# A change to a kernel

A Trainium2 kernel in raw Bass. Each change is traced through the code before it is run; then its result is given, and at the end why.

## The inputs

From the reference program:

~~~python
D_MODEL = 1024
BATCH = 1
SEQ = 1024
DEPTH = 1
DEC_BATCH = 8
DEC_SEQ = 4
PAST_LEN = 2048
PAGE_SIZE = 128
EXPAND = 2
D_MIX = EXPAND * D_MODEL
D_ATTN = D_MIX // 2
D_CONV = D_MIX - D_ATTN
HEAD_DIM = 64
N_HEADS = D_ATTN // HEAD_DIM
N_KV = 2
HPG = N_HEADS // N_KV
D_KV = N_KV * HEAD_DIM
BLK = 64
N_SEL = 16
WINDOW = 512
CMP_HID = 2 * HEAD_DIM
CONV_W = 3
N_BUCKETS = 32
MAX_DIST = 128
Q_BLOCK = 128
EPS = 1e-6
NEG = -1e30
PROJ_SIZES = (D_ATTN, D_KV, D_KV, D_KV, D_KV, D_KV, D_KV, 3 * N_HEADS, D_CONV, D_CONV, D_CONV, D_MIX)
D_IN = sum(PROJ_SIZES)
kernel_name = "hymba_nsa_shortconv_adaln_step"
_drawn_inputs = setup_inputs
def setup_inputs(seed: int = 0) -> dict:
    key = jax.random.key(seed)
    ks = jax.random.split(key, 32)
    n_pages = PAST_LEN // PAGE_SIZE
    n_used = DEC_BATCH * n_pages
    n_pool = n_used + n_used // 4
    win_buf = min(WINDOW, PAST_LEN)
    def nrm(k, shape, s=1.0):
        return s * jax.random.normal(k, shape, jnp.float32)
    page_table = jax.random.permutation(ks[0], n_pool)[:n_used].reshape(DEC_BATCH, n_pages).astype(jnp.int32)
    kv_page = (DEPTH, n_pool, PAGE_SIZE, N_KV, HEAD_DIM)
    kv_win = (DEPTH, DEC_BATCH, win_buf, N_KV, HEAD_DIM)
    return {
        "x_prompt": nrm(ks[1], (BATCH, SEQ, D_MODEL)),
        "x_sample": nrm(ks[2], (DEC_BATCH, DEC_SEQ, D_MODEL)),
        "cache_k_cmp": nrm(ks[3], kv_page),
        "cache_v_cmp": nrm(ks[4], kv_page),
        "cache_k_slc": nrm(ks[5], kv_page),
        "cache_v_slc": nrm(ks[6], kv_page),
        "cache_k_win": nrm(ks[7], kv_win),
        "cache_v_win": nrm(ks[8], kv_win),
        "state_conv": nrm(ks[9], (DEPTH, DEC_BATCH, CONV_W - 1, D_CONV)),
        "page_table": page_table,
        "c_prompt": nrm(ks[10], (BATCH, D_MODEL)),
        "c_sample": nrm(ks[11], (DEC_BATCH, D_MODEL)),
        "ada_w": nrm(ks[12], (DEPTH, D_MODEL, 3 * D_MODEL), 0.5 * D_MODEL ** -0.5),
        "ada_b": nrm(ks[13], (DEPTH, 3 * D_MODEL), 0.02),
        "norm_g": 1.0 + nrm(ks[14], (DEPTH, D_MODEL), 0.02),
        "w_in": nrm(ks[15], (DEPTH, D_MODEL, D_IN), D_MODEL ** -0.5),
        "cmp_pe_k": nrm(ks[16], (DEPTH, BLK, HEAD_DIM), 0.1),
        "cmp_w1_k": nrm(ks[17], (DEPTH, BLK * HEAD_DIM, CMP_HID), (BLK * HEAD_DIM) ** -0.5),
        "cmp_w2_k": nrm(ks[18], (DEPTH, CMP_HID, HEAD_DIM), CMP_HID ** -0.5),
        "cmp_pe_v": nrm(ks[19], (DEPTH, BLK, HEAD_DIM), 0.1),
        "cmp_w1_v": nrm(ks[20], (DEPTH, BLK * HEAD_DIM, CMP_HID), (BLK * HEAD_DIM) ** -0.5),
        "cmp_w2_v": nrm(ks[21], (DEPTH, CMP_HID, HEAD_DIM), CMP_HID ** -0.5),
        "conv_w": nrm(ks[22], (DEPTH, CONV_W, D_CONV), 0.5),
        "w_out": nrm(ks[23], (DEPTH, D_MIX, D_MODEL), D_MIX ** -0.5),
        "rel_bias": nrm(ks[24], (N_BUCKETS, N_HEADS), 0.5),
        "final_g": 1.0 + nrm(ks[25], (D_MODEL,), 0.02),
    }
def setup_inputs(seed=0):
    import zlib
    import numpy as np
    out = dict(_drawn_inputs(seed))
    spreads = {}
    factors = {'cache_k_cmp': 4.714,
     'cache_v_cmp': 3.38,
     'cache_k_slc': 7.066,
     'cache_v_slc': 6.008,
     'cmp_pe_k': 8.0,
     'cmp_pe_v': 8.0,
     'rel_bias': 3.376,
     'final_g': 2.803}
    for name, (base, spread) in spreads.items():
        noise = np.random.default_rng([zlib.crc32(name.encode()), seed]).standard_normal(out[name].shape)
        drawn = base * np.exp(spread * noise) if base else spread * noise
        out[name] = __import__('jax').numpy.asarray(drawn.astype(out[name].dtype))
    for name, factor in factors.items():
        out[name] = (out[name] * factor).astype(out[name].dtype)
    return out
~~~

## The kernel

This version passes the check below. Parts that the changes do not touch are left out, as marked.

~~~python
from contextlib import ExitStack
import concourse.bass as bass
from concourse import mybir
ALU = mybir.AluOpType
ACT = mybir.ActivationFunctionType
AX = mybir.AxisListType
F32 = mybir.dt.float32
F32R = mybir.dt.float32r
I32 = mybir.dt.int32
P = 128
D = 1024
S = 1024
NB, TS = 8, 4
# ... lines 14 to 16 left out
NTT = S // P + 1
CH = TOK // 3
PAST, PAGE, WIN, BLK = 2048, 128, 512, 64
NH, NG, HD = 16, 2, 64
HPG = NH // NG
DKV = NG * HD
NPT = 16
NPB = S // BLK
NSB = PAST // BLK
# ... lines 26 to 32 left out
C_KC, C_VC, C_KS, C_VS, C_KW, C_VW, C_G = (i * DKV for i in range(7))
CC, HC, BC, ZC, ZA, QQ = range(6)
# ... lines 35 to 41 stand in the diff
          final_g, k_ident, k_stack2, k_group, k_before, k_row, k_cmpd, k_edge, k_wedge, k_any,
          y_prompt, y_sample, p_kc, p_vc, p_ks, p_vs, p_kw, p_vw, p_cv,
# ... lines 44 to 47 left out
    def sb(name, shape, dt=F32, cx=None):
        return (cx or ctx).enter_context(nc.sbuf_tensor(name, shape, dt))
    def sem(name):
        return ctx.enter_context(nc.semaphore(name))
# ... lines 52 to 54 left out
        return bass.AP(ap.tensor, off, [list(x) for x in dims])
    def f32(ap):
        return ap.bitcast(F32)
    with ctx:
        PS = ctx.enter_context(nc.psum_tensor("PS", [P, 8, 512], F32))
# ... lines 60 to 65 left out
        ident = sb("ident", [P, P])
        gate = sb("gate", [9, D])
        qs = sb("qs", [P, 8, SAMP])
        vcol = sb("vcol", [P, 8, 29])
# ... lines 70 to 75 stand in the diff
        pgs = sb("pgs", [P, NB], I32)
        sg = sb("sg", [P, NTT, 3 * NH])
        kcs = sb("kcs", [P, NB * NSB])
        vcs = sb("vcs", [NSB, NB, DKV])
        kcp = sb("kcp", [P, NG, 2 * NPB], F32R)
        vcp = sb("vcp", [P, NG, P], F32R)
# ... lines 82 to 103 left out
        ssq = sb("ssq", [P, NTT], cx=c0)
        ms = sb("ms", [P, NTT], cx=c0)
        rms = sb("rms", [P, NTT], cx=c0)
# ... lines 107 to 129 left out
        tailr = sb("tailr", [18, D], cx=c2)
# ... lines 131 to 140 stand in the diff
        c4 = ExitStack()
        ksh, ksl, kwh, kwl = (sb(n, [P, NG, S], F32R, c4) for n in ("ksh", "ksl", "kwh", "kwl"))
        vsx, vwx = (sb(n, [P, 8, NG, P], F32R, c4) for n in ("vsx", "vwx"))
        near = sb("near", [P, NH, 2 * P], F32R, c4)
        edge = sb("edge", [P, P], cx=c4)
        edger = sb("edger", [P, P], F32R, c4)
# ... lines 147 to 155 stand in the diff
        rrec = sb("rrec", [P, 3, 8], cx=c4)
        rg = sb("rg", [P, 3, 8], cx=c4)
        qb = [sb(f"qb{i}", [P, 4, P], F32R, c4) for i in range(4)]
        pth = [sb(f"pth{i}", [P, 512], F32R, c4) for i in range(2)]
        ptl = [sb(f"ptl{i}", [P, 512], F32R, c4) for i in range(2)]
# ... lines 161 to 166 stand in the diff
        grp = sb("grp", [P, P], cx=c5)
        before = sb("before", [P, NSB, NSB], cx=c5)
# ... lines 169 to 209 left out
        yf = sb("yf", [P, D], cx=c6)
        yo = sb("yo", [P, D], cx=c6)
        s6 = sb("s6", [P, 4], cx=c6)
        c6.close()
        const_ld, c_ld, row_st, rel_ld = sem("const_ld"), sem("c_ld"), sem("row_st"), sem("rel_ld")
        adaw_ld = [sem(f"adaw_ld{i}") for i in range(2)]
# ... lines 216 to 222 stand in the diff
        w_hi, w_lo, p2_mm = sem("w_hi"), sem("w_lo"), sem("p2_mm")
        p2_ev = [sem(f"p2_ev{i}") for i in range(2)]
        q_hi, y_rdy, tail_rdy, tail_t, tail_ev = (sem(n) for n in
            ("q_hi", "y_rdy", "tail_rdy", "tail_t", "tail_ev"))
        ych_st, zab_st, q_st = sem("ych_st"), sem("zab_st"), sem("q_st")
        tb_mm, tb_ev, tb_rel = sem("tb_mm"), sem("tb_ev"), sem("tb_rel")
# ... lines 229 to 237 stand in the diff
        s_mm, m_rdy, mc_rdy, e_done, ec_done, r_rdy, n_act, n_dve, t_mm, pt_hi, pt_lo, pv_mm, o_ev, r_mm, r_ev = (sem(n) for n in
            ("s_mm", "m_rdy", "mc_rdy", "e_done", "ec_done", "r_rdy", "n_act", "n_dve", "t_mm", "pt_hi", "pt_lo", "pv_mm", "o_ev", "r_mm", "r_ev"))
        q_ld = [sem(f"q_ld{i}") for i in range(4)]
        za_ld = [sem(f"za_ld{i}") for i in range(2)]
        mix_st = [sem(f"mix_st{i}") for i in range(2)]
        c5_ld, g_st, gr_ld = sem("c5_ld"), sem("g_st"), sem("gr_ld")
        kg_ld = [sem(f"kg_ld{i}") for i in range(2)]
        vg_ld = [sem(f"vg_ld{i}") for i in range(4)]
        kw_ld = [sem(f"kw_ld{i}") for i in range(2)]
        vw_ld = [sem(f"vw_ld{i}") for i in range(4)]
        q5_rdy, nbn_rdy, t5, ev5, s5c_mm, m5c, e5c, pn_rdy, imp_mm, s5_mm, s5_ev, m5, e5, p5, b5_rd, o5_mm, o5_cp, ot_t, mix5_rdy, mix5_st, kn_t, kn_ev = (
            sem(n) for n in ("q5_rdy nbn_rdy t5 ev5 s5c_mm m5c e5c pn_rdy imp_mm s5_mm s5_ev m5 e5 p5 b5_rd o5_mm o5_cp ot_t mix5_rdy mix5_st kn_t kn_ev".split()))
# ... lines 250 to 257 stand in the diff
            return u // 16, u // 8 % 2, u % 8
# ... lines 259 to 264 left out
        ON_ACT = {0: ACT_A, 1: ACT_B}
        tile0 = [0]
        for w in range(NI):
# ... lines 268 to 274 stand in the diff
                self.eng, self.s, self.n = eng, s, 0
# ... lines 276 to 294 left out
        def _(sp):
# ... lines 296 to 307 left out
            sp.wait_ge(kv_mm, 2 * NTT)
# ... lines 309 to 322 left out
            sp.wait_ge(tail_ev, 8)
# ... lines 324 to 348 stand in the diff
            def load_q(u):
# ... lines 350 to 433 left out
        def _(po):
# ... lines 435 to 449 left out
            for tt in range(NTT):
                if tt >= 2:
                    po.wait_ge(x_t, tt - 1)
                src = xp[:, tt, :] if tt < NTT - 1 else xs
                po.dma_start(xb[tt % 2][0:rows_of(tt), :], src).then_inc(x_ld[tt % 2], 16)
            po.wait_ge(tb_ev, 1)
            rv = rows[:, :]
            po.dma_start(rowd, bass.AP(rv.tensor, rv.offset, [list(rv.ap[0]), [0, P], [1, XW]])).then_inc(row_st, 16)
            po.wait_ge(kv_ev, 2 * NTT)
            for which, (dst, col, t0) in enumerate(((p_kc, C_KC, 0), (p_vc, C_VC, 0), (p_ks, C_KS, 0), (p_vs, C_VS, 0),
                                 (p_kw, C_KW, 4), (p_vw, C_VW, 4))):
                po.dma_start(dst.rearrange("l b (t p) g d -> p (l b t) (g d)", p=P), kvt[:, t0:8, col:col + DKV]).then_inc(kc_st if which < 2 else out_st, 16)
                nout[0] += 0 if which < 2 else 16
            for dst, col in ((s_kc, C_KC), (s_vc, C_VC), (s_ks, C_KS), (s_vs, C_VS)):
                po.dma_start(dst.rearrange("l b t g d -> (l b t) (g d)"), kvs[0:SAMP, col:col + DKV]).then_inc(out_st, 16)
                nout[0] += 16
            for dst, buf, col in ((s_kw, cache_k_win, C_KW), (s_vw, cache_v_win, C_VW)):
                po.dma_start(dst[0, :, 0:WIN - TS, :, :].rearrange("b t g d -> b (t g d)"),
                             buf[0, :, TS:WIN, :, :].rearrange("b t g d -> b (t g d)")).then_inc(out_st, 16)
                for b in range(NB):
# ... lines 470 to 475 stand in the diff
                po.wait_ge(p2_ev[0], 3 * j + 3)
                po.dma_start(zad[j], zab[:, :]).then_inc(zab_st, 16)
                po.wait_ge(p2_ev[1], 3 * j + 3)
                for g in range(2):
                    half = slice(64 * g, 64 * g + 64)
                    po.dma_start(f32(qst[8 * g + j, 0:64, :]), f32(qhi[half, 0:S])).then_inc(q_st, 16)
                    po.dma_start(f32(qst[8 * g + j, 64:128, :]), f32(qlo[half, 0:S])).then_inc(q_st, 16)
            po.wait_ge(tail_ev, 8)
            po.dma_start(p_cv.rearrange("l b r c -> (l b r) c"), tailr[0:2, :]).then_inc(tail_st, 16)
            po.dma_start(s_cv.rearrange("l b r c -> (l b r) c"), tailr[2:18, :]).then_inc(tail_st, 16)
# ... lines 486 to 489 left out
            po.wait_ge(row_st, 16)
# ... lines 491 to 507 stand in the diff
            po.wait_ge(sg_rdy, 2)
# ... lines 509 to 512 left out
            po.wait_ge(pv_mm, tile0[NI])
# ... lines 514 to 516 left out
            for b in range(NB):
# ... lines 518 to 521 left out
                po.indirect_dma_start(flat2(kb[b % 2]), None, ksrc, bass.IndirectOffsetOnAxis(idxs[:, b:b + 1], 0)).then_inc(kg_ld[b % 2], 16)
# ... lines 523 to 536 left out
        def _(pe):
# ... lines 538 to 609 left out
            def tails(j):
# ... lines 611 to 613 left out
                pe.transpose(PS[0:18, 6, 0:P], tail[:, :], ident[:, :]).then_inc(tail_t, 1)
# ... lines 615 to 620 left out
                pe.wait_ge(p2_ev[e], 24)
# ... lines 622 to 645 stand in the diff
                for m in range(32):
                    if m < 31:
# ... lines 648 to 668 stand in the diff
                for half in range(2):
                    for q in range(4):
                        ins = pe.transpose(PS[:, 2 * a + half, q * P:(q + 1) * P], kvt[:, 4 * half + q, col:col + DKV], ident[:, :])
                    ins.then_inc(kt_t, 1)
            pe.wait_ge(kt_hi, 4)
# ... lines 674 to 681 stand in the diff
                if h == 0:
                    pe.wait_ge(q_ld[u % 4], 16 * (u // 4 + 1))
                if n >= 2:
                    pe.wait_ge(e_done, n - 1)
                b0 = 2 * (n % 2)
                q = qb[u % 4][:, h, :]
                kh, kl = (ksh, ksl) if w % 2 == 0 else (kwh, kwl)
                k, parts = keys_of(w)
                a = (i + 1) * P - k
                for c, m in enumerate(parts):
                    last, masked = c == len(parts) - 1, w % 2 and i >= 4 and c == 0
                    pe.matmul(PS[:, b0 + c, 0:m], q, kh[:, g, a:a + m], start=True, stop=False)
                    ins = pe.matmul(PS[:, b0 + c, 0:m], q, kl[:, g, a:a + m], start=False, stop=not (last or masked))
                    if masked:
                        ins = pe.matmul(PS[:, b0 + c, 0:P], identr[:, :], edger[:, :], start=False, stop=not last)
                    if last:
                        r = min(2 * P, k)
                        head = HPG * g + 4 * hs + h
                        pe.matmul(PS[:, b0 + c, m - r:m], identr[:, :], near[:, head, 2 * P - r:2 * P], start=False, stop=False)
                        ins = pe.matmul(PS[:, b0 + c, m - r:m], identr[:, :], nearl[:, head, 2 * P - r:2 * P], start=False, stop=True)
                    a += m
                if w % 2 and h == 3:
                    for hh in range(4):
                        c0_ = 384 + 2 * NPB * hh
                        ins = pe.matmul(PS[:, b0 + 1, c0_:c0_ + 2 * NPB], qb[u % 4][:, hh, :], kcp[:, g, :], start=True, stop=True)
                ins.then_inc(s_mm, 1)
            def turn_p(w, t):
# ... lines 709 to 716 left out
                for h in range(4):
                    cmp_ = w % 2 and t == tiles_of(w) - 1
                    src = prc[w % 3][:, h, :] if cmp_ else pr[w % 3][:, h, t * P:(t + 1) * P]
# ... lines 720 to 740 left out
            for w in range(2):
                for h in range(4):
                    scores(w, h)
            behind = None
# ... lines 745 to 754 stand in the diff
                            behind = (w, t)
# ... lines 756 to 760 left out
            pe.wait_ge(pt_lo, tile0[NI])
# ... lines 762 to 868 left out
        def _(act):
            def hi(tt):
                n = rows_of(tt)
                act.wait_ge(h_ev, tt + 1)
                act.activation(hhi[:, :, tt * P:tt * P + n], h32[:, :, 0:n], ACT.Copy).then_inc(h_hi, 1)
            def kv_evac(tt, c):
                m, n = 2 * tt + c, rows_of(tt)
                act.wait_ge(kv_mm, m + 1)
                cols = slice(c * KV0, c * KV0 + (KV0, KV1)[c])
                act.activation(kvt[:, tt, cols] if tt < NTT - 1 else kvs[0:n, cols], PS[0:n, KVB[m % 4], 0:(KV0, KV1)[c]], ACT.Copy).then_inc(kv_ev, 1)
            for tt in range(NTT):
                n = rows_of(tt)
                act.wait_ge(x_ld[tt % 2], 16 * (tt // 2 + 1))
                if tt:
# ... lines 883 to 891 stand in the diff
                    act.wait_ge(ada_ev, 6)
                    act.wait_ge(wk_ld, 32)
                    for c in range(2):
                        act.activation(wkh[c][:, :, :], wkr[c][:, :, :], ACT.Copy).then_inc(wk_hi, 1)
# ... lines 896 to 901 left out
            act.wait_ge(kv_mm, 2 * NTT)
            act.wait_ge(h_lo, NTT)
            def split(j, kind, first):
                n = NK * j + kind
                act.wait_ge(wr_ld[kind % 2], wr_count(j, kind))
                if not first:
                    act.wait_ge(p2_mm, n - 1)
                act.activation(wh[kind % 2][:, :, :], wr[kind % 2][:, :, :], ACT.Copy).then_inc(w_hi, 1)
            def ev(j, kind):
                n = NK * j + kind
                src = PS[:, 3 * (kind % 2):3 * (kind % 2) + 3, 0:CH]
# ... lines 913 to 939 left out
            for c in range(2):
                for m in range(32):
                    act.wait_ge(x3_t, 64 * c + 2 * m + 2)
                    if 32 * c + m >= 2:
                        act.wait_ge(x3_mm, 32 * c + m - 1)
                    bank = (2 * m + 1) % 4
                    for g in range(NG):
                        ins = act.activation(xt[m % 2][64:128, g, :], PS[64 * g:64 * g + 64, bank, 0:CB], ACT.Copy)
                    ins.then_inc(xe[1], 1)
# ... lines 949 to 966 stand in the diff
                    for g in range(NG):
                        for r in range(2):
                            ins = act.activation(kh[64 * r:64 * r + 64, g, 512 * half:512 * half + 512], PS[64 * g:64 * g + 64, 2 * a + half, :], ACT.Copy)
                    ins.then_inc(kt_hi, 1)
            for v, col in ((vsx, C_VS), (vwx, C_VW)):
                act.activation(v[:, :, :, 0:64], kvt[:, 0:8, col:col + DKV].rearrange("p t (g d) -> p t g d", g=NG), ACT.Copy).then_inc(vb_hi, 1)
            act.wait_ge(c4_ld, 64)
            act.activation(identr[:, :], ident[:, :], ACT.Copy).then_inc(vb_hi, 1)
            act.activation(edger[:, :], edge[:, :], ACT.Copy).then_inc(vb_hi, 1)
            act.activation(near[:, :, :], nearr, ACT.Copy).then_inc(vb_hi, 1)
            def exps(w, h):
                n, u = 4 * w + h, w // 2
                g, hs, i = unit(u)
                act.wait_ge(m_rdy, n + 1)
                if h == 0 and w >= 3:
                    act.wait_ge(t_mm, tile0[w - 2])
                k, parts = keys_of(w)
                b0, r = 2 * (n % 2), w % 3
                out = pr[r][:, h, 0:k].rearrange("p (a b) -> p a b", a=len(parts))
                act.activation(out, PS[:, b0:b0 + len(parts), 0:parts[0]], ACT.Exp, bias=nm[:, r, h:h + 1], accum_out=rsum[:, r, h:h + 1]).then_inc(e_done, 1)
                if w % 2 and h == 3:
                    act.wait_ge(mc_rdy, u + 1)
                    act.activation(prc[r][:, :, 0:2 * i + 2], cs[:, :, 0:2 * i + 2], ACT.Exp).then_inc(ec_done, 1)
# ... lines 990 to 995 left out
            def high(w, t):
# ... lines 997 to 1000 left out
                act.activation(pth[tc % 2][:, :], PS[:, 4 + tc % 2, :], ACT.Copy).then_inc(pt_hi, 1)
            def sums(u):
# ... lines 1003 to 1005 left out
                act.activation(osb[:, :], PS[:, 6, :], ACT.Copy).then_inc(o_ev, 1)
            for w in range(2):
                for h in range(4):
                    exps(w, h)
            scale(0)
            behind, ahead = None, None
# ... lines 1012 to 1026 stand in the diff
                    behind = w // 2
            sums(NU - 1)
            act.wait_ge(r_mm, NU)
            act.wait_ge(kn_t, 1)
            act.activation(knt[:, :, :], PS[:, 5, 256:256 + 2 * SAMP].rearrange("p (a c) -> p a c", a=2), ACT.Copy).then_inc(kn_ev, 1)
            gi = [0]
            def copy_group(dst, k=P, m=4):
                n = gi[0]
                act.wait_ge(t5, n + 1)
                act.activation(dst, PS[0:k, 6 + n % 2, 0:m * P].rearrange("p (a c) -> p a c", a=m), ACT.Copy).then_inc(ev5, 1)
# ... lines 1037 to 1071 left out
            def wo_high(j):
                act.wait_ge(wo_ld[j % 2], 16 * (2 * (j // 2 + 1) if j < 8 else 8 + (j - 8) // 2 + 1))
                act.activation(woh[:, j, :], wor[j % 2][:, :], ACT.Copy).then_inc(wo_hi, 1)
            def mix_high(tt):
                n = rows_of(tt)
                act.wait_ge(mr_ld[tt % 2], 16 * (tt // 2 + 1))
                if tt:
                    act.wait_ge(y_mm, tt)
                act.activation(mh[:, :, 0:n], mr[tt % 2][:, :, 0:n], ACT.Copy).then_inc(m_hi, 1)
            def squares(tt):
                n = rows_of(tt)
# ... lines 1083 to 1091 stand in the diff
            for tt in range(NTT):
                if tt + 1 < NTT:
# ... lines 1094 to 1096 left out
        def _(dve):
# ... lines 1098 to 1100 left out
            dve.wait_ge(idx_ld, 16 * (2 + NB))
            dve.wait_ge(idx_a, 1)
# ... lines 1103 to 1108 stand in the diff
            dve.wait_ge(ct_dve, 1)
            dve.tensor_tensor(relx[0:32, :], relx[0:32, :], rel31[:, :], ALU.subtract).then_inc(tb_rel, 1)
            for ch in range(6):
                dve.wait_ge(ada_mm, ch + 1)
                out = adar[:, 512 * ch:512 * ch + 512] if ch < 4 else gate[:, 512 * (ch - 4):512 * (ch - 3)]
                dve.tensor_tensor(out, PS[0:9, 1 + ch % 2, :], adab[:, 512 * ch:512 * ch + 512], ALU.add).then_inc(ada_ev, 1)
# ... lines 1115 to 1117 left out
            dve.scalar_tensor_tensor(scA[:, :, :], both[:, 8:16, :], 1.0, ext(vcol[:, :, 9], (0, 9)), ALU.add, ALU.mult).then_inc(ada_col, 1)
# ... lines 1119 to 1121 left out
            dve.tensor_copy(tcmp[:, :, :], PS[:, 7, XW:XW + 64].rearrange("p (m h) -> p m h", m=4)).then_inc(tb_ev, 1)
# ... lines 1123 to 1131 stand in the diff
                    for c in range(2):
                        dve.wait_ge(wk_hi, c + 1)
                        dve.tensor_tensor(wkl[c][:, :, :], wkr[c][:, :, :], f32(wkh[c][:, :, :]), ALU.subtract).then_inc(wk_lo, 1)
                dve.wait_ge(x_t, tt + 1)
                bank = 3 + 2 * (tt % 2)
                for k in range(KC):
                    src = PS[:, bank + k // 4, P * (k % 4):P * (k % 4) + n]
# ... lines 1139 to 1156 left out
            def split(j, kind, first):
                n = NK * j + kind
                dve.wait_ge(w_hi, n + 1)
                if not first:
                    dve.wait_ge(p2_mm, n - 1)
                dve.tensor_tensor(wl[kind % 2][:, :, :], wr[kind % 2][:, :, :], f32(wh[kind % 2][:, :, :]), ALU.subtract).then_inc(w_lo, 1)
            def ev(j, kind):
                n = NK * j + kind
                src = PS[:, 3 * (kind % 2):3 * (kind % 2) + 3, 0:CH]
# ... lines 1166 to 1208 left out
            for c in range(2):
                for m in range(32):
                    dve.wait_ge(x3_t, 64 * c + 2 * m + 1)
                    if 32 * c + m >= 2:
                        dve.wait_ge(x3_mm, 32 * c + m - 1)
                    bank = (2 * m) % 4
                    for g in range(NG):
                        ins = dve.tensor_copy(xt[m % 2][0:64, g, :], PS[64 * g:64 * g + 64, bank, 0:CB])
                    ins.then_inc(xe[0], 1)
# ... lines 1218 to 1234 stand in the diff
                    cols = slice(512 * half, 512 * half + 512)
                    for g in range(NG):
# ... lines 1237 to 1240 left out
            for n, (v, col) in enumerate(((vsx, C_VS), (vwx, C_VW))):
                dve.wait_ge(vb_hi, n + 1)
                dve.tensor_tensor(v[:, :, :, 64:128], kvt[:, 0:8, col:col + DKV].rearrange("p t (g d) -> p t g d", g=NG), f32(v[:, :, :, 0:64]), ALU.subtract).then_inc(vb_lo, 1)
# ... lines 1244 to 1248 left out
            dve.tensor_tensor(nearl[:, :, :], nearr, f32(near[:, :, :]), ALU.subtract).then_inc(vb_lo, 1)
# ... lines 1250 to 1323 left out
            for w in range(NI):
                for h, part in enumerate(slots(w)):
                    for t in part or [None]:
# ... lines 1327 to 1330 left out
                        if t in (None, part.start) and w + 2 < NI:
                            maxima(w + 2, h)
# ... lines 1333 to 1339 stand in the diff
            low(*behind)
            gate_o(NU - 1)
            dve.wait_ge(pv_mm, tile0[NI])
# ... lines 1343 to 1431 left out
            def mix_low(tt):
                n = rows_of(tt)
                dve.wait_ge(m_hi, tt + 1)
                dve.tensor_tensor(ml[:, :, 0:n], mr[tt % 2][:, :, 0:n], f32(mh[:, :, 0:n]), ALU.subtract).then_inc(m_lo, 1)
            mix_low(0)
            for j in range(16):
                dve.wait_ge(wo_hi, j + 1)
                dve.tensor_tensor(wol[:, j, :], wor[j % 2][:, :], f32(woh[:, j, :]), ALU.subtract).then_inc(wo_lo, 1)
            dve.wait_ge(c6_ld, 32)
            for tt in range(NTT):
                n, b0 = rows_of(tt), 2 * (tt % 4)
                if tt + 1 < NTT:
# ... lines 1444 to 1450 stand in the diff
                    dve.wait_ge(c6_ld, 48)
                dve.tensor_tensor(yf[0:n, :], out, gbc[0:n, :], ALU.mult).then_inc(y_ev, 1)
# ... lines 1453 to 1461 stand in the diff
        'cache_k_win', 'cache_v_win', 'state_conv', 'page_table', 'c_prompt', 'c_sample', 'ada_w',
        'ada_b', 'norm_g', 'w_in', 'cmp_pe_k', 'cmp_w1_k', 'cmp_w2_k', 'cmp_pe_v', 'cmp_w1_v',
        'cmp_w2_v', 'conv_w', 'w_out', 'rel_bias', 'final_g']
# ... lines 1465 to 1512 left out
~~~

## The check

Each version is built for the chip and then run in the instruction-level simulator with its race detector on. The run must end, and the outputs must be finite and agree with the reference within bounds. A version can fail by a data race, a semaphore race, a deadlock, NaN or inf, wrong values, a read of memory that it has not written, or a refusal by the build. The simulator fills memory that was never written with NaN and refuses most reads of bytes that still belong to an earlier tile.

## Change 1, to the kernel above

~~~diff
--- before.py
+++ after.py
@@ -35,7 +35,7 @@
 NK = 6
 XR, XW = 255, 384
 CB = 2 * P + NPB + 1
-ACT_A, ACT_B = {0}, {0}
+ACT_A, ACT_B = {0, 1}, {0, 1}
 def build(nc: "bass.Bass", x_prompt, x_sample, cache_k_cmp, cache_v_cmp, cache_k_slc, cache_v_slc, cache_k_win,
           cache_v_win, state_conv, page_table, c_prompt, c_sample, ada_w, ada_b, norm_g, w_in,
           cmp_pe_k, cmp_w1_k, cmp_w2_k, cmp_pe_v, cmp_w1_v, cmp_w2_v, conv_w, w_out, rel_bias,
@@ -70,6 +70,7 @@
         tcmp = sb("tcmp", [P, 4, NH])
         sc = sb("sc", [P, 4])
         idxc = sb("idxc", [P, 2], I32)
+        idxq = sb("idxq", [P, 2, 4], I32)
         idxs = sb("idxs", [P, NB], I32)
         pidx = sb("pidx", [P, 2], I32)
         pgc = sb("pgc", [P, 2], I32)
@@ -131,10 +132,11 @@
         c2.close()
         cA.close()
         c3 = ExitStack()
-        xbl = [sb(f"xbl{i}", [P, BLK * DKV], cx=c3) for i in range(2)]
-        xpl = sb("xpl", [NPB + 1, BLK * DKV], cx=c3)
-        w1 = sb("w1", [P, 32, P], cx=c3)
-        w2 = sb("w2", [P, P], cx=c3)
+        QT = BLK // 4 * DKV
+        xq = [None] + [sb(f"xq{i}", [P, 2, QT], cx=c3) for i in (1, 2, 3)]
+        xpq = [sb(f"xpq{i}", [NPB + 1, QT], cx=c3) for i in range(4)]
+        w1 = [sb(f"w1{i}", [P, 32, P], cx=c3) for i in range(2)]
+        w2 = [sb(f"w2{i}", [P, P], cx=c3) for i in range(2)]
         xt = [sb(f"xt{i}", [P, NG, CB], cx=c3) for i in range(2)]
         hs3 = sb("hs3", [P, NG, CB], cx=c3)
         c3.close()
@@ -147,9 +149,8 @@
         identr = sb("identr", [P, P], F32R, c4)
         stack2 = sb("stack2", [P, 64], cx=c4)
         anyc = sb("anyc", [P, 1], cx=c4)
-        pr = [sb(f"pr{i}", [P, 4, S], cx=c4) for i in range(3)]
+        pr = [sb(f"pr{i}", [P, 4, S], cx=c4) for i in range(2)]
         prc = [sb(f"prc{i}", [P, 4, P], cx=c4) for i in range(3)]
-        nearr = pr[2][:, :, :].rearrange("p a (b c) -> p (a b) c", c=2 * P)
         cs = sb("cs", [P, 4, NPB], cx=c4)
         nm = sb("nm", [P, 3, 8], cx=c4)
         rsum = sb("rsum", [P, 3, 8], cx=c4)
@@ -161,6 +162,9 @@
         osb = sb("osb", [P, 512], cx=c4)
         zau = [sb(f"zau{i}", [P, 4, P], cx=c4) for i in range(2)]
         mixs = [sb(f"mixs{i}", [P, 4, P], cx=c4) for i in range(2)]
+        pr.append(sb("pr2", [P, 4, S], cx=c4))
+        nearr = pr[2][:, :, :].rearrange("p a (b c) -> p (a b) c", c=2 * P)
+        xq[0] = pr[2][:, :, :].rearrange("p (a b) c -> p a (b c)", a=2)
         c4.close()
         c5 = ExitStack()
         NSEL, NWIN = PAST // P, WIN // P
@@ -216,7 +220,7 @@
         ct_pe, ct_dve, ada_mm, ada_ev, ada_t, ada_col = (sem(n) for n in
             ("ct_pe", "ct_dve", "ada_mm", "ada_ev", "ada_t", "ada_col"))
         x_ld = [sem(f"x_ld{i}") for i in range(2)]
-        x_ms, x_rms, x_sq, x_n, x_t, h_ev, h_hi, h_lo = (sem(n) for n in ("x_ms", "x_rms", "x_sq", "x_n", "x_t", "h_ev", "h_hi", "h_lo"))
+        x_ms, x_act, x_n, x_t, h_ev, h_hi, h_lo = (sem(n) for n in ("x_ms", "x_act", "x_n", "x_t", "h_ev", "h_hi", "h_lo"))
         wk_ld, wk_hi, wk_lo, kv_mm, kv_ev = (sem(n) for n in ("wk_ld", "wk_hi", "wk_lo", "kv_mm", "kv_ev"))
         dch, pch = sem("dch"), sem("pch")
         wr_ld = [sem(f"wr_ld{i}") for i in range(2)]
@@ -229,9 +233,10 @@
         out_st, tail_st = sem("out_st"), sem("tail_st")
         nout = [0]
         idx_ld, idx_a, idx_b, kc_st = sem("idx_ld"), sem("idx_a"), sem("idx_b"), sem("kc_st")
-        xbl_ld = [sem(f"xbl_ld{i}") for i in range(2)]
-        xpl_ld, w12_ld, x3_t, x3_mm, pe_rdy, hs_rdy, k3_mm, v3_mm, k3_hi, k3_ev, v3_ev, v3_hi = (sem(n) for n in
-            ("xpl_ld", "w12_ld", "x3_t", "x3_mm", "pe_rdy", "hs_rdy", "k3_mm", "v3_mm", "k3_hi", "k3_ev", "v3_ev", "v3_hi"))
+        xq_ld = [sem(f"xq_ld{i}") for i in range(4)]
+        xp_ld = [sem(f"xp_ld{i}") for i in range(4)]
+        w2_ld, x3_t, x3_mm, pe_rdy, hs_rdy, c3_mm, c3_hi, c3_ev = (sem(n) for n in
+            ("w2_ld", "x3_t", "x3_mm", "pe_rdy", "hs_rdy", "c3_mm", "c3_hi", "c3_ev"))
         xe = [sem(f"xe{i}") for i in range(2)]
         c4_ld, kt_t, kt_hi, kt_lo, vb_hi, vb_lo, sg_rdy, pad0 = (sem(n) for n in
             ("c4_ld", "kt_t", "kt_hi", "kt_lo", "vb_hi", "vb_lo", "sg_rdy", "pad0"))
@@ -250,8 +255,8 @@
         wo_ld = [sem(f"wo_ld{i}") for i in range(2)]
         mr_ld = [sem(f"mr_ld{i}") for i in range(2)]
         xf_ld = [sem(f"xf_ld{i}") for i in range(2)]
-        c6_ld, wo_hi, wo_lo, m_hi, m_lo, y_mm, y_ev, y_sum, y_sq, y_ms, y_rms, y_out, y_st = (
-            sem(n) for n in "c6_ld wo_hi wo_lo m_hi m_lo y_mm y_ev y_sum y_sq y_ms y_rms y_out y_st".split())
+        c6_ld, wo_hi, wo_lo, m_hi, m_lo, y_mm, y_ev, y_sum, y_act, y_ms, y_out, y_st = (
+            sem(n) for n in "c6_ld wo_hi wo_lo m_hi m_lo y_mm y_ev y_sum y_act y_ms y_out y_st".split())
         NU = 32
         NI = 2 * NU
         def unit(u):
@@ -268,7 +273,7 @@
             tile0.append(tile0[-1] + tiles_of(w))
         def slots(w):
             n = tiles_of(w)
-            cuts = [(n * q + 3) // 4 for q in range(5)]
+            cuts = [(n * q + 2) // 4 for q in range(5)]
             return [range(cuts[q], cuts[q + 1]) for q in range(4)]
         class Chain:
             def __init__(self, eng, s):
@@ -324,25 +329,25 @@
             sp.wait_ge(ych_st, 16 * 8)
             sp.wait_ge(zab_st, 16 * 8)
             sp.wait_ge(q_st, 16 * 32)
-            for c, (pe_, w1_, w2_, rows_) in enumerate(((cmp_pe_k, cmp_w1_k, cmp_w2_k, p_kc), (cmp_pe_v, cmp_w1_v, cmp_w2_v, p_vc))):
+            sp.wait_ge(kc_st, 32)
+            sp.wait_ge(tail_st, 32)
+            for c, (pe_, w1_, rows_) in enumerate(((cmp_pe_k, cmp_w1_k, p_kc), (cmp_pe_v, cmp_w1_v, p_vc))):
+                for q in range(4):
+                    n, toks = 4 * c + q, slice(16 * q, 16 * q + 16)
+                    if n >= 4:
+                        sp.wait_ge(x3_t, 16 * (n - 3))
+                    sp.dma_start(w1[c][:, 8 * q:8 * q + 8, :], w1_.rearrange("l (t p) c -> p (l t) c", p=P)[:, 8 * q:8 * q + 8, :]).then_inc(xp_ld[q], 16)
+                    sp.dma_start(xpq[q][0:NPB, :], rows_.rearrange("l b (n t) g d -> (l b n) t (g d)", t=BLK)[:, toks, :]).then_inc(xp_ld[q], 16)
+                    for g in range(NG):
+                        sp.dma_start(xpq[q][NPB:NPB + 1, :].rearrange("p (t c) -> p t c", c=DKV)[:, :, 64 * g:64 * g + 64], pe_[:, toks, :]).then_inc(xp_ld[q], 16)
                 if c == 0:
-                    sp.wait_ge(kc_st, 32)
-                    sp.wait_ge(tail_st, 32)
-                else:
-                    sp.wait_ge(x3_t, 64)
-                sp.dma_start(xpl[0:NPB, :], rows_.rearrange("l b (n t) g d -> (l b n) (t g d)", t=BLK)).then_inc(xpl_ld, 16)
-                for g in range(NG):
-                    sp.dma_start(xpl[NPB:NPB + 1, :].rearrange("p (t c) -> p t c", c=DKV)[:, :, 64 * g:64 * g + 64], pe_).then_inc(xpl_ld, 16)
-                if c:
-                    sp.wait_ge(x3_mm, 32)
-                sp.dma_start(w1[:, :, :], w1_.rearrange("l (t p) c -> p (l t) c", p=P)).then_inc(w12_ld, 16)
-                if c:
-                    sp.wait_ge(k3_mm, 1)
-                for a in range(2):
-                    sp.dma_start(w2[:, 64 * a:64 * a + 64], w2_.rearrange("l p c -> (l p) c")).then_inc(w12_ld, 16)
-            sp.wait_ge(v3_mm, 1)
+                    for a in range(2):
+                        for t, src in zip(w2, (cmp_w2_k, cmp_w2_v)):
+                            sp.dma_start(t[:, 64 * a:64 * a + 64], src.rearrange("l p c -> (l p) c")).then_inc(w2_ld, 16)
             sp.wait_ge(row_st, 16)
+            sp.wait_ge(x3_t, 80)
             sp.dma_start(nearr, flat(rowd, P - 1, [(XW - 1, P), (P * XW, NH), (1, 2 * P)])).then_inc(c4_ld, 16)
+            sp.wait_ge(c3_mm, 2)
             sp.dma_start(edge[:, :], k_edge).then_inc(c4_ld, 16)
             sp.dma_start(stack2[:, :], k_stack2).then_inc(c4_ld, 16)
             sp.dma_start(anyc[:, :], k_any).then_inc(c4_ld, 16)
@@ -470,6 +475,15 @@
                     po.dma_start(dst[0, b, WIN - TS:WIN, :, :].rearrange("t g d -> t (g d)"),
                                  kvs[TS * b:TS * b + TS, col:col + DKV]).then_inc(out_st, 16)
                 nout[0] += 16 * 9
+            def gather_quarter(c, q):
+                cache = (cache_k_cmp, cache_v_cmp)[c]
+                src = cache.rearrange("l n (e t) g d -> (l n e) (t g d)", e=8)
+                for T in range(2):
+                    po.indirect_dma_start(xq[q][:, T, :], None, src, bass.IndirectOffsetOnAxis(idxq[:, T, q:q + 1], 0)).then_inc(xq_ld[q], 16)
+            po.wait_ge(idx_b, 3)
+            po.wait_ge(kv_mm, 2 * NTT)
+            po.wait_ge(h_lo, NTT)
+            gather_quarter(0, 0)
             for j in range(8):
                 po.wait_ge(y_rdy, j + 1)
                 po.dma_start(mixd[8 + j], ych[:, :]).then_inc(ych_st, 16)
@@ -491,17 +505,16 @@
             po.wait_ge(tail_st, 32)
             for e in (0, 1):
                 po.wait_ge(p2_ev[e], 24)
-            po.wait_ge(idx_b, 2)
-            for c, cache in enumerate((cache_k_cmp, cache_v_cmp)):
-                src = cache.rearrange("l n (h t) g d -> (l n h) (t g d)", h=2)
-                for T in range(2):
-                    if c:
-                        po.wait_ge(x3_t, 64)
-                    po.indirect_dma_start(xbl[T][:, :], None, src, bass.IndirectOffsetOnAxis(idxc[:, T:T + 1], 0)).then_inc(xbl_ld[T], 16)
-            po.wait_ge(xbl_ld[0], 32)
-            po.wait_ge(xbl_ld[1], 32)
+            for c in range(2):
+                for q in range(4):
+                    if 4 * c + q >= 4:
+                        po.wait_ge(x3_t, 16 * (4 * c + q - 3))
+                    if 4 * c + q:
+                        gather_quarter(c, q)
+            for q in range(4):
+                po.wait_ge(xq_ld[q], 2 * 32)
             po.memset(f32(vcp[:, :, :]), 0.0).then_inc(pad0, 1)
-            po.wait_ge(v3_mm, 1)
+            po.wait_ge(c3_mm, 2)
             for r in range(3):
                 ins = po.memset(prc[r][:, :, :], 0.0)
             ins.then_inc(pad0, 1)
@@ -622,24 +635,22 @@
             pe.wait_ge(tail_ev, 8)
             for c in range(2):
                 def turn(t):
-                    if t == 0:
-                        pe.wait_ge(xbl_ld[0], 16 * (c + 1))
-                        pe.wait_ge(xbl_ld[1], 16 * (c + 1))
-                        pe.wait_ge(xpl_ld, 48 * (c + 1))
+                    q = t // 16
+                    if t % 16 == 0:
+                        pe.wait_ge(xq_ld[q], 32 * (c + 1))
+                        pe.wait_ge(xp_ld[q], 64 * (c + 1))
                     n = 64 * c + t
                     if n >= 4:
                         pe.wait_ge(xe[t % 2], n // 2 - 1)
-                    col = slice(t * DKV, (t + 1) * DKV)
-                    pe.transpose(PS[:, t % 4, 0:P], xbl[0][:, col], ident[:, :])
-                    pe.transpose(PS[:, t % 4, P:2 * P], xbl[1][:, col], ident[:, :])
-                    pe.transpose(PS[:, t % 4, 2 * P:CB], xpl[:, col], ident[0:NPB + 1, 0:NPB + 1]).then_inc(x3_t, 1)
+                    col = slice(t % 16 * DKV, (t % 16 + 1) * DKV)
+                    pe.transpose(PS[:, t % 4, 0:P], xq[q][:, 0, col], ident[:, :])
+                    pe.transpose(PS[:, t % 4, P:2 * P], xq[q][:, 1, col], ident[:, :])
+                    pe.transpose(PS[:, t % 4, 2 * P:CB], xpq[q][:, col], ident[0:NPB + 1, 0:NPB + 1]).then_inc(x3_t, 1)
                 def pair(m):
-                    if m == 0:
-                        pe.wait_ge(w12_ld, 48 * (c + 1))
                     for e in (0, 1):
                         pe.wait_ge(xe[e], 32 * c + m + 1)
                     for g in range(NG):
-                        ins = pe.matmul(PS[:, 4 + g, 0:CB], w1[:, m, :], xt[m % 2][:, g, :], start=(m == 0), stop=(m == 31))
+                        ins = pe.matmul(PS[:, 4 + g, 0:CB], w1[c][:, m, :], xt[m % 2][:, g, :], start=(m == 0), stop=(m == 31))
                     ins.then_inc(x3_mm, 1)
                 turn(0)
                 turn(1)
@@ -648,21 +659,22 @@
                         turn(2 * m + 2)
                         turn(2 * m + 3)
                     pair(m)
+                pe.wait_ge(w2_ld, 64)
                 pe.wait_ge(hs_rdy, c + 1)
                 if c == 0:
                     for g in range(NG):
-                        pe.matmul(PS[64 * g:64 * g + 64, 6, 0:2 * P], w2[:, 0:64], hs3[:, g, 0:2 * P], start=True, stop=True)
+                        pe.matmul(PS[64 * g:64 * g + 64, 6, 0:2 * P], w2[c][:, 0:64], hs3[:, g, 0:2 * P], start=True, stop=True)
                     for g in range(NG):
-                        ins = pe.matmul(PS[:, 7, NPB * g:NPB * g + NPB], w2[:, :], hs3[:, g, 2 * P:2 * P + NPB], start=True, stop=True)
-                    ins.then_inc(k3_mm, 1)
+                        ins = pe.matmul(PS[:, 7, NPB * g:NPB * g + NPB], w2[c][:, :], hs3[:, g, 2 * P:2 * P + NPB], start=True, stop=True)
+                    ins.then_inc(c3_mm, 1)
                 else:
-                    pe.wait_ge(k3_ev, 2)
+                    pe.wait_ge(c3_ev, 2)
                     for b in range(NB):
                         for g in range(NG):
-                            pe.matmul(PS[0:NSB, 6 + b // 4, (b % 4) * P + 64 * g:(b % 4) * P + 64 * g + 64], hs3[:, g, NSB * b:NSB * b + NSB], w2[:, 0:64], start=True, stop=True)
+                            pe.matmul(PS[0:NSB, 6 + b // 4, (b % 4) * P + 64 * g:(b % 4) * P + 64 * g + 64], hs3[:, g, NSB * b:NSB * b + NSB], w2[c][:, 0:64], start=True, stop=True)
                     for g in range(NG):
-                        ins = pe.matmul(PS[0:NPB, 4, 64 * g:64 * g + 64], hs3[:, g, 2 * P:2 * P + NPB], w2[:, 0:64], start=True, stop=True)
-                    ins.then_inc(v3_mm, 1)
+                        ins = pe.matmul(PS[0:NPB, 4, 64 * g:64 * g + 64], hs3[:, g, 2 * P:2 * P + NPB], w2[c][:, 0:64], start=True, stop=True)
+                    ins.then_inc(c3_mm, 1)
             pe.wait_ge(xe[0], 64)
             pe.wait_ge(xe[1], 64)
             for a, col in enumerate((C_KS, C_KW)):
@@ -674,8 +686,7 @@
             pe.wait_ge(kt_lo, 4)
             pe.wait_ge(vb_hi, 2)
             pe.wait_ge(vb_lo, 2)
-            pe.wait_ge(v3_ev, 3)
-            pe.wait_ge(k3_ev, 2)
+            pe.wait_ge(c3_ev, 5)
             def scores(w, h):
                 u, n = w // 2, 4 * w + h
                 g, hs, i = unit(u)
@@ -745,10 +756,10 @@
             for w in range(NI):
                 for h, part in enumerate(slots(w)):
                     for t in part or [None]:
+                        if t in (None, part.start) and w + 2 < NI:
+                            scores(w + 2, h)
                         if t is not None:
                             turn_p(w, t)
-                        if t in (None, part.start) and w + 2 < NI:
-                            scores(w + 2, h)
                         if t is not None:
                             if behind:
                                 values(*behind)
@@ -883,9 +894,9 @@
                     act.wait_ge(h_lo, tt)
                     act.wait_ge(h_hi, tt)
                 act.activation(h32[0:n, :, :].rearrange("p a b -> p (a b)"), xb[tt % 2][0:n, :], ACT.Square,
-                               accum_out=ssq[0:n, tt:tt + 1]).then_inc(x_sq, 1)
+                               accum_out=ssq[0:n, tt:tt + 1]).then_inc(x_act, 1)
                 act.wait_ge(x_ms, tt + 1)
-                act.activation(rms[0:n, tt:tt + 1], ms[0:n, tt:tt + 1], ACT.Sqrt).then_inc(x_rms, 1)
+                act.activation(rms[0:n, tt:tt + 1], ms[0:n, tt:tt + 1], ACT.Sqrt).then_inc(x_act, 1)
                 if tt == 0:
                     act.wait_ge(ada_t, 1)
                     act.wait_ge(ada_mm, 6)
@@ -949,18 +960,18 @@
                 act.wait_ge(pe_rdy, c + 1)
                 act.wait_ge(x3_mm, 32 * (c + 1))
                 if c:
-                    act.wait_ge(k3_mm, 1)
+                    act.wait_ge(c3_mm, 1)
                 for g in range(NG):
                     ins = act.activation(hs3[:, g, :], PS[:, 4 + g, 0:CB], ACT.Silu, bias=pebias[:, c:c + 1])
                 ins.then_inc(hs_rdy, 1)
                 if c == 0:
-                    act.wait_ge(k3_mm, 1)
-                    act.activation(kcp[:, :, 0:NPB], PS[:, 7, 0:2 * NPB].rearrange("p (g n) -> p g n", g=NG), ACT.Copy).then_inc(k3_hi, 1)
+                    act.wait_ge(c3_mm, 1)
+                    act.activation(kcp[:, :, 0:NPB], PS[:, 7, 0:2 * NPB].rearrange("p (g n) -> p g n", g=NG), ACT.Copy).then_inc(c3_hi, 1)
                 else:
-                    act.wait_ge(v3_mm, 1)
+                    act.wait_ge(c3_mm, 2)
                     act.wait_ge(pad0, 1)
-                    act.activation(vcp[0:NPB, :, 0:64], PS[0:NPB, 4, 0:P].rearrange("p (g d) -> p g d", g=NG), ACT.Copy).then_inc(v3_hi, 1)
-            act.wait_ge(v3_mm, 1)
+                    act.activation(vcp[0:NPB, :, 0:64], PS[0:NPB, 4, 0:P].rearrange("p (g d) -> p g d", g=NG), ACT.Copy).then_inc(c3_hi, 1)
+            act.wait_ge(c3_mm, 2)
             for a, kh in enumerate((ksh, kwh)):
                 for half in range(2):
                     act.wait_ge(kt_t, 2 * a + half + 1)
@@ -1012,15 +1023,15 @@
             for w in range(NI):
                 for h, part in enumerate(slots(w)):
                     for t in part or [None]:
+                        if t in (None, part.start):
+                            if ahead:
+                                exps(*ahead)
+                            ahead = (w + 2, h) if w + 2 < NI else None
                         if t is not None:
                             high(w, t)
                             if behind is not None:
                                 sums(behind)
                                 behind = None
-                        if t in (None, part.start):
-                            if ahead:
-                                exps(*ahead)
-                            ahead = (w + 2, h) if w + 2 < NI else None
                     if w + 1 < NI and h == 2:
                         scale(w + 1)
                 if w % 2:
@@ -1083,9 +1094,9 @@
                 act.wait_ge(y_sum, tt + 1)
                 if tt:
                     act.wait_ge(y_st, 16 * tt)
-                act.activation(yo[0:n, :], yf[0:n, :], ACT.Square, accum_out=s6[0:n, 0:1]).then_inc(y_sq, 1)
+                act.activation(yo[0:n, :], yf[0:n, :], ACT.Square, accum_out=s6[0:n, 0:1]).then_inc(y_act, 1)
                 act.wait_ge(y_ms, tt + 1)
-                act.activation(s6[0:n, 2:3], s6[0:n, 1:2], ACT.Sqrt).then_inc(y_rms, 1)
+                act.activation(s6[0:n, 2:3], s6[0:n, 1:2], ACT.Sqrt).then_inc(y_act, 1)
             mix_high(0)
             for j in range(16):
                 wo_high(j)
@@ -1103,6 +1114,10 @@
             link(dve.tensor_scalar(pidx[:, 1:2], pidx[:, 0:1], 7, None, ALU.bitwise_and))
             link(dve.tensor_scalar(pidx[:, 0:1], pidx[:, 0:1], 1, None, ALU.bitwise_and))
             dve.scalar_tensor_tensor(idxc[:, :], pgc[:, :], 2, ext(bass.AP(pidx[:, 0:1].tensor, pidx[:, 0:1].offset, [list(pidx[:, 0:1].ap[0])]), (0, 2)), ALU.mult, ALU.add).then_inc(idx_b, 1)
+            dve.wait_ge(idx_b, 1)
+            for q in range(4):
+                ins = dve.tensor_scalar(idxq[:, :, q], idxc[:, :], 4, q, ALU.mult, ALU.add)
+            ins.then_inc(idx_b, 1)
             dve.scalar_tensor_tensor(idxs[:, :], pgs[:, :], 8, ext(bass.AP(pidx[:, 1:2].tensor, pidx[:, 1:2].offset, [list(pidx[:, 1:2].ap[0])]), (0, NB)), ALU.mult, ALU.add).then_inc(idx_b, 1)
             dve.wait_ge(ct_pe, 1)
             dve.tensor_copy(vcol[:, :, :], PS[:, 7, 0:232].rearrange("p (k c) -> p k c", c=29)).then_inc(ct_dve, 1)
@@ -1123,9 +1138,9 @@
             for tt in range(NTT):
                 n = rows_of(tt)
                 one = slice(tt, tt + 1)
-                dve.wait_ge(x_sq, tt + 1)
+                dve.wait_ge(x_act, 2 * tt + 1)
                 dve.tensor_scalar(ms[0:n, one], ssq[0:n, one], 1.0 / D, EPS, ALU.mult, ALU.add).then_inc(x_ms, 1)
-                dve.wait_ge(x_rms, tt + 1)
+                dve.wait_ge(x_act, 2 * tt + 2)
                 link(dve.reciprocal(rstd[0:n, one], rms[0:n, one]))
                 dve.tensor_scalar(xb[tt % 2][0:n, :], xb[tt % 2][0:n, :], rstd[0:n, one], None, ALU.mult).then_inc(x_n, 1)
                 if tt == 0:
@@ -1218,17 +1233,17 @@
                 dve.wait_ge(x3_mm, 32 * (c + 1))
                 dve.tensor_copy(pebias[:, c:c + 1], PS[:, 4, CB - 1:CB]).then_inc(pe_rdy, 1)
                 if c == 0:
-                    dve.wait_ge(k3_mm, 1)
-                    dve.wait_ge(k3_hi, 1)
-                    dve.tensor_copy(kcs[:, :], PS[:, 6, 0:2 * P]).then_inc(k3_ev, 1)
-                    dve.tensor_tensor(kcp[:, :, NPB:2 * NPB], PS[:, 7, 0:2 * NPB].rearrange("p (g n) -> p g n", g=NG), f32(kcp[:, :, 0:NPB]), ALU.subtract).then_inc(k3_ev, 1)
+                    dve.wait_ge(c3_mm, 1)
+                    dve.wait_ge(c3_hi, 1)
+                    dve.tensor_copy(kcs[:, :], PS[:, 6, 0:2 * P]).then_inc(c3_ev, 1)
+                    dve.tensor_tensor(kcp[:, :, NPB:2 * NPB], PS[:, 7, 0:2 * NPB].rearrange("p (g n) -> p g n", g=NG), f32(kcp[:, :, 0:NPB]), ALU.subtract).then_inc(c3_ev, 1)
                 else:
-                    dve.wait_ge(v3_mm, 1)
-                    dve.wait_ge(v3_hi, 1)
+                    dve.wait_ge(c3_mm, 2)
+                    dve.wait_ge(c3_hi, 2)
                     for q in range(2):
-                        dve.tensor_copy(vcs[:, 4 * q:4 * q + 4, :], PS[0:NSB, 6 + q, :].rearrange("p (b c) -> p b c", c=DKV)).then_inc(v3_ev, 1)
-                    dve.tensor_tensor(vcp[0:NPB, :, 64:128], PS[0:NPB, 4, 0:P].rearrange("p (g d) -> p g d", g=NG), f32(vcp[0:NPB, :, 0:64]), ALU.subtract).then_inc(v3_ev, 1)
-            dve.wait_ge(v3_mm, 1)
+                        dve.tensor_copy(vcs[:, 4 * q:4 * q + 4, :], PS[0:NSB, 6 + q, :].rearrange("p (b c) -> p b c", c=DKV)).then_inc(c3_ev, 1)
+                    dve.tensor_tensor(vcp[0:NPB, :, 64:128], PS[0:NPB, 4, 0:P].rearrange("p (g d) -> p g d", g=NG), f32(vcp[0:NPB, :, 0:64]), ALU.subtract).then_inc(c3_ev, 1)
+            dve.wait_ge(c3_mm, 2)
             for a, (kh, kl) in enumerate(((ksh, ksl), (kwh, kwl))):
                 for half in range(2):
                     dve.wait_ge(kt_hi, 2 * a + half + 1)
@@ -1333,7 +1348,7 @@
                     if w + 1 < NI:
                         if h == 1:
                             factors(w + 1)
-                        for hh in ((), (0, 1), (2,), (3,))[h]:
+                        for hh in ((), (0, 1), (2, 3), ())[h]:
                             scale(w + 1, hh)
                     if h == 3 and w % 2 == 0 and w:
                         gate_o(w // 2 - 1)
@@ -1444,7 +1459,7 @@
                     mix_low(tt + 1)
                 dve.wait_ge(y_mm, tt + 1)
                 if tt:
-                    dve.wait_ge(y_sq, tt)
+                    dve.wait_ge(y_act, 2 * tt)
                     dve.wait_ge(y_out, tt)
                 out = PS[0:n, b0:b0 + 2, :].rearrange("p a b -> p (a b)")
                 if tt == NTT - 1:
@@ -1453,9 +1468,9 @@
                 dve.wait_ge(y_ev, tt + 1)
                 dve.wait_ge(xf_ld[tt % 2], 16 * (tt // 2 + 1))
                 dve.tensor_tensor(yf[0:n, :], yf[0:n, :], xf[tt % 2][0:n, :], ALU.add).then_inc(y_sum, 1)
-                dve.wait_ge(y_sq, tt + 1)
+                dve.wait_ge(y_act, 2 * tt + 1)
                 dve.tensor_scalar(s6[0:n, 1:2], s6[0:n, 0:1], 1.0 / D, EPS, ALU.mult, ALU.add).then_inc(y_ms, 1)
-                dve.wait_ge(y_rms, tt + 1)
+                dve.wait_ge(y_act, 2 * tt + 2)
                 link(dve.reciprocal(s6[0:n, 3:4], s6[0:n, 2:3]))
                 dve.scalar_tensor_tensor(yo[0:n, :], yf[0:n, :], s6[0:n, 3:4], fgb[0:n, :], ALU.mult, ALU.mult).then_inc(y_out, 1)
 _INS = ['x_prompt', 'x_sample', 'cache_k_cmp', 'cache_v_cmp', 'cache_k_slc', 'cache_v_slc',
~~~

### Trace

1. Hunks in order.
 - `ACT_A, ACT_B` go from `{0}` to `{0, 1}`: head split of `scale`.
 - New `idxq` [P,2,4] I32.
 - c3: `xbl`, `xpl`, `w1`, `w2` become `xq[1..3]`, `xpq[0..3]`, `w1[2]`, `w2[2]`.
 - c4: `pr[2]` moves to the end; `nearr` and `xq[0]` are views of it.
 - Semaphores: `x_act`, `y_act`, `c3_mm`, `c3_hi`, `c3_ev` merged; `xq_ld`, `xp_ld`, `w2_ld` new.
 - `slots` rounds with +2.
 - SP and Pool load the compression inputs in quarters; the first quarter is gathered before the `j` loop.
 - PE `turn`/`pair` use quarters; `scores` moves before `turn_p`; ACT `exps` moves before `high`.
 - DVE computes `idxq`; its `scale` heads go `(0,1)`, `(2,3)` at h=1, h=2.

2. Space and aliasing. QT = 16*128 = 2048, so `xq[1..3]` take 49152 B, `xpq` 32768, `w1` 32768, `w2` 1024, `xt` 4368, `hs3` 2184: 122264 B. The old c3 summed to 121752. In c4, what precedes `pr2`: 65536 (ksh to near), 1796 (edge, edger, identr, stack2, anyc), 32768 (`pr`), 6144 (`prc`), 640 (cs, nm, rsum, rrec, rg), 8192 (qb), 8192 (pth, ptl), 2048, 4096, 4096: 133508 B. c3 and c4 open at one base, so `xq[0]` lies above c3's end. c4's total is unchanged; the persistent part grows by 32 B. No overlap between `xq[0]` and c3.

3. Does the early gather land on live phase-2 bytes? `gather_quarter(0, 0)` follows waits on `idx_b` 3, `kv_mm` 2*NTT and `h_lo` NTT, so the key-value matmuls and the h split are over, but c2 and cA are live. Their declarations are left out, as is the place of `rows`, whose `rowd` DMA is awaited only later. Whether c2 ends below 133508 cannot be summed. No printed line shows a conflict; this stays a residual risk.

4. Are the indices right? `idxc` = 2*page + half; `idxq` = 4*idxc + q. The source view has e=8 per page, rows of 16 tokens * 128 = 2048 elements, so row 8*page + 4*half + q is the proper quarter. The largest index is below 1280, exact in fp32. DVE waits `idx_b` 1 (its own `idxc` write) before reading. `idx_b` reaches 2 with the fourth `idxq` op and 3 with `idxs`, and Pool waits for 3. All incrementers are on DVE. `idxq[:, T, q:q+1]` is [P,1], and the destination [P,2048] matches.

5. Quarter reuse. Each `(c,q)` adds 2*16 to `xq_ld[q]` and 4*16 to `xp_ld[q]` (w1, rows, two pe pieces). PE waits 32*(c+1) and 64*(c+1) at t = 0, 16, 32, 48. First: 32 and 64. Refill n=4 waits `x3_t` 16: turns 0..15 of c=0 have completed, having passed the first full counts, so no two rounds mix on a semaphore. Last refill n=7 waits 64, which c=0 reaches without any c=1 load. `pair(7)` follows `turn(16)`, and `pair(m)` reads w1 quarter m//8, covered by the wait at turn 16*(m//8). `w1[1]` and `w2` are separate buffers; `w2_ld` gets four DMAs, 64, as PE waits.

6. Are those DMAs legal? `xpq[q][0:NPB, :]` is [16,2048], its source [16,16,128]: equal element counts and order, different rank. Does the builder accept that? The Trainium skill does not say; printed plain DMAs mostly match ranks. The runs are contiguous, so the values agree if it builds. The pe piece is [1,16,64] on both sides, and the w1 piece [P,8,128] on both.

7. First writes into c3. SP now fills bytes 49152..65536, which Pool filled before. SP holds `zab_st`, `q_st`, `ych_st`, `kc_st` and `tail_st`; `zab_st` 128 and `q_st` 512 imply `p2_ev[0]` and `p2_ev[1]` 24, Pool's own condition. Ordered.

8. `nearr` over `xq[0]`. SP waits `x3_t` 80 = 64 + 16, so c=1 turns 0..15 are done and both gathers into `xq[0]` were consumed. Next, `c3_mm` 2 precedes `edge`, `stack2`, `anyc`, whose bytes lie in c3. ACT, DVE and Pool take the same `c3_mm` 2 before writing c4. Closed.

9. Merged counts. `x_act`: Square tt makes 2tt+1, Sqrt tt 2tt+2, both on ACT, which the Trainium skill calls strict FIFO; Sqrt tt also waits `x_ms`, which DVE raises only after 2tt+1. `y_act`: the reuse wait 2*tt means both ACT ops of tt-1, stronger than before. `c3_mm` 1 then 2 from PE; `c3_hi` 1 then 2 from ACT; `c3_ev` 2 then 5 from DVE. PE's waits 2 and 5 match. Semaphore totals: -1 -1 -3 +2 +3 = 0.

10. Slots. n=1: cuts 0,0,1,1,1; n=2: 0,1,1,2,2; n=8: 0,2,4,6,8. Every tile appears once, in order, and all three engines call `slots`. Empty slots run the `[None]` trip, so `scores` and `exps` still happen.

11. Can the new order deadlock? Slot (w,2) on PE issues `scores(w+2, 2)`, needing exps(w+2,0), which ACT runs at the start of (w,1). That needs maxima(w+2,0) in DVE slot (w,0), whose scores PE issued in (w,0), and ACT's highs of (w,0), whose `turn_p` came earlier. Likewise h=1 needs exps(w+1,3) at ACT (w,0), and h=3 needs exps(w+2,1) at ACT (w,2). ACT's `scale(w+1)` after h=2 needs `factors(w+1)`, which DVE runs at the end of (w,1) with exps(w+1,3) already done. For h=0, ACT waits `t_mm` tile0[w], past tiles only. At the end `ahead` becomes None and exps(NI-1,3) runs at slot (NI-2,0). No cycle.

12. Does earlier `scores` hit a bank still read? It waits `e_done` n-1, so exps of n-2, the bank pair's last user, is done, and maxima preceded it. The compressed columns are read for `cs` in left-out lines. The suspect case is n=1 at w=16, where slot 0 is empty and no `pt_lo` wait intervenes: `scores(18,1)` uses bank 2 (k = 256, assuming one part), while the compressed columns of window 17 sit in bank 3. No meeting on that reading.

13. Heads on ACT. DVE's heads ()/(0,1)/(2,3)/() still cover all four before slot (w+1,0). With `{0, 1}` on ACT, the `n_act` and `n_dve` counts come from left-out lines that have `ON_ACT` to draw on; nothing printed contradicts them.

14. Weighing. No printed line yields a fault. The riskiest new access is the early write of `xq[0]` into `pr2`: against c3 it is closed by the byte sum (122264 < 133508), against phase 1 by the `kv_mm` and `h_lo` waits, and its reuse by `sp.wait_ge(x3_t, 80)`. Unseen c2 extents and the rank mismatch remain. The forecast is a pass.

Verdict before the run: it passes the check (chance of passing: 77 in 100).

### Result

The version passed the check.

## Why change 1 passed

A near version failed with a semaphore race:

~~~text
SemaphoreRace: SP (I-209) increments semaphore 156:xp_ld0 from 64 to 80 and is not ordered after PE (I-5198)'s wait for it >= 64, which can be met by SP (I-191) (incremented it to 16), SP (I-192) (incremented it to 32), SP (I-193) (incremented it to 48), SP (I-194) (incremented it to 64) and also by SP (I-192) (incremented it to 32), SP (I-193) (incremented it to 48), SP (I-194) (incremented it to 64) and this update: on hardware the wait may pass after either.
~~~

From that version to this one:

~~~diff
--- before.py
+++ after.py
@@ -332,15 +332,17 @@
             sp.wait_ge(kc_st, 32)
             sp.wait_ge(tail_st, 32)
-            for c, (pe_, w1_, w2_, rows_) in enumerate(((cmp_pe_k, cmp_w1_k, cmp_w2_k, p_kc), (cmp_pe_v, cmp_w1_v, cmp_w2_v, p_vc))):
+            for c, (pe_, w1_, rows_) in enumerate(((cmp_pe_k, cmp_w1_k, p_kc), (cmp_pe_v, cmp_w1_v, p_vc))):
                 for q in range(4):
                     n, toks = 4 * c + q, slice(16 * q, 16 * q + 16)
-                    sp.dma_start(w1[c][:, 8 * q:8 * q + 8, :], w1_.rearrange("l (t p) c -> p (l t) c", p=P)[:, 8 * q:8 * q + 8, :]).then_inc(xp_ld[q], 16)
                     if n >= 4:
                         sp.wait_ge(x3_t, 16 * (n - 3))
+                    sp.dma_start(w1[c][:, 8 * q:8 * q + 8, :], w1_.rearrange("l (t p) c -> p (l t) c", p=P)[:, 8 * q:8 * q + 8, :]).then_inc(xp_ld[q], 16)
                     sp.dma_start(xpq[q][0:NPB, :], rows_.rearrange("l b (n t) g d -> (l b n) t (g d)", t=BLK)[:, toks, :]).then_inc(xp_ld[q], 16)
                     for g in range(NG):
                         sp.dma_start(xpq[q][NPB:NPB + 1, :].rearrange("p (t c) -> p t c", c=DKV)[:, :, 64 * g:64 * g + 64], pe_[:, toks, :]).then_inc(xp_ld[q], 16)
-                for a in range(2):
-                    sp.dma_start(w2[c][:, 64 * a:64 * a + 64], w2_.rearrange("l p c -> (l p) c")).then_inc(w2_ld, 16)
+                if c == 0:
+                    for a in range(2):
+                        for t, src in zip(w2, (cmp_w2_k, cmp_w2_v)):
+                            sp.dma_start(t[:, 64 * a:64 * a + 64], src.rearrange("l p c -> (l p) c")).then_inc(w2_ld, 16)
             sp.wait_ge(row_st, 16)
             sp.wait_ge(x3_t, 80)
@@ -658,5 +660,5 @@
                         turn(2 * m + 3)
                     pair(m)
-                pe.wait_ge(w2_ld, 32 * (c + 1))
+                pe.wait_ge(w2_ld, 64)
                 pe.wait_ge(hs_rdy, c + 1)
                 if c == 0:
~~~

The tightest place is the refill of `xp_ld[q]`. Each (c,q) puts four DMAs on it, 16 each, so PE's `pe.wait_ge(xp_ld[q], 64 * (c + 1))` is 64 in round 0 and 128 in round 1. This holds only if each round-1 increment is ordered after PE's wait for 64, or after the four round-0 increments that this wait counts.

What orders it is `sp.wait_ge(x3_t, 16 * (n - 3))`, placed before all four DMAs. For n=4 it needs `x3_t` 16, and PE raises that only by turns 0 to 15, which follow the wait on `xp_ld[0]`.

In the near version the `w1[c]` DMA stood above that wait. Nothing then held back the c=1, q=0 weight load. In the message, I-191 to I-194 take `xp_ld0` from 0 to 64 in steps of 16, and I-209 takes it from 64 to 80. I-209 is therefore the fifth increment, and in the near version the fifth DMA on `xp_ld[0]` is that weight load. By the message the wait can be met without I-191: the increments of I-192, I-193 and I-194 plus this update also meet >= 64.

The rule is in the message: a wait must not be satisfiable by other increments. The Trainium skill's DMA page gives the chip side: a wait can pass early when in-flight DMAs share one semaphore. I-191 is by the same count the first round's own weight load, so PE reading weights that have not landed is the likely harm; that was not run.

The trace in hindsight. The forecast was right. Step 5 decided it: its 16 for n=4, its 64 and 128 counts, and "no two rounds mix on a semaphore" close exactly the near version's fault. Recounting gives the same 122264 and 133508 bytes, the same semaphore total of zero and the same slot cuts.

The pass settles in the simulator the rank mismatch doubted in step 6 and the residual risk of the early gather in step 3. Steps 3, 12 and 13 rested partly on left-out lines: the c2 extents, the reads for `cs`, and the `n_act` and `n_dve` counts. The message names no second fault. The `w2_ld` lines of the repair close the same pattern there: in the near version the c=1 loads of `w2` waited only for `x3_t` 64, which PE reaches before its wait for `w2_ld` 32.

To carry over. When loads are split into rounds that reuse one DMA semaphore, check that every DMA of the next round, even one into a fresh buffer, is issued only after the consumer has passed its wait for the previous round, or after the previous round's increments that this wait counts.
